# A change to a kernel

A Trainium2 kernel in Tile. Each change is traced through the code before it is run; then its result is given, and at the end why.

## The inputs

From the reference program:

~~~python
D_MODEL = 4096
BATCH = 1
SEQ = 256
DEPTH = 1
HEAD_DIM = 128
DILATED_GROUPS = ((128, 1), (512, 4), (2048, 16))
N_GROUPS = len(DILATED_GROUPS)
HEADS_PER_GROUP = D_MODEL // 512
N_HEADS = HEADS_PER_GROUP * N_GROUPS
QKV_WIDTH = N_HEADS * HEAD_DIM
ATTN_WIDTH = HEADS_PER_GROUP * HEAD_DIM
FOURIER_WIDTH = D_MODEL // 2
FOURIER_GROUPS = 8
FOURIER_GROUP_DIM = FOURIER_WIDTH // FOURIER_GROUPS
N_BRANCHES = 2
ROPE_THETA = 10000.0
NORM_EPS = 1e-6
NEG_INF = -1e30
IN_SPLITS = (QKV_WIDTH, QKV_WIDTH, QKV_WIDTH, ATTN_WIDTH, FOURIER_WIDTH, FOURIER_WIDTH, N_BRANCHES * D_MODEL)
IN_WIDTH = sum(IN_SPLITS)
kernel_name = "hybrid_dilated_attn_fnet_gated_block"
_drawn_inputs = setup_inputs
def setup_inputs(seed: int = 0) -> dict:
    key = jax.random.key(seed)
    ks = jax.random.split(key, 9)
    f32 = jnp.float32
    x = jax.random.normal(ks[0], (BATCH, SEQ, D_MODEL), f32)
    norm_gain = 1.0 + 0.02 * jax.random.normal(ks[1], (DEPTH, D_MODEL), f32)
    w_in = jax.random.normal(ks[2], (DEPTH, D_MODEL, IN_WIDTH), f32) * D_MODEL ** -0.5
    gate_bias = 0.01 * jax.random.normal(ks[3], (DEPTH, N_BRANCHES * D_MODEL), f32)
    w_branch_attn = jax.random.normal(ks[4], (DEPTH, ATTN_WIDTH, D_MODEL), f32) * ATTN_WIDTH ** -0.5
    w_branch_fourier = jax.random.normal(ks[5], (DEPTH, FOURIER_WIDTH, D_MODEL), f32) * FOURIER_WIDTH ** -0.5
    w_out = jax.random.normal(ks[6], (DEPTH, D_MODEL, D_MODEL), f32) * D_MODEL ** -0.5
    final_norm_gain = 1.0 + 0.02 * jax.random.normal(ks[7], (D_MODEL,), f32)
    return {"x": x, "norm_gain": norm_gain, "w_in": w_in, "gate_bias": gate_bias,
            "w_branch_attn": w_branch_attn, "w_branch_fourier": w_branch_fourier,
            "w_out": w_out, "final_norm_gain": final_norm_gain}
def setup_inputs(seed=0):
    import zlib
    import numpy as np
    out = dict(_drawn_inputs(seed))
    spreads = {}
    factors = {'norm_gain': 8.0, 'gate_bias': 41.931, 'final_norm_gain': 7.981}
    for name, (base, spread) in spreads.items():
        noise = np.random.default_rng([zlib.crc32(name.encode()), seed]).standard_normal(out[name].shape)
        drawn = base * np.exp(spread * noise) if base else spread * noise
        out[name] = __import__('jax').numpy.asarray(drawn.astype(out[name].dtype))
    for name, factor in factors.items():
        out[name] = (out[name] * factor).astype(out[name].dtype)
    return out
~~~

## The kernel

This version passes the check below. Parts that the changes do not touch are left out, as marked.

~~~python
from contextlib import ExitStack
import numpy as np
import concourse.bass as bass
import concourse.tile as tile
from concourse import mybir
from concourse._compat import with_exitstack
from concourse.masks import make_identity
F32 = mybir.dt.float32
F32R = mybir.dt.float32r
AF = mybir.ActivationFunctionType
ALU = mybir.AluOpType
AX = mybir.AxisListType
PSUM = bass.MemoryType.PSUM
P = 128
D = 4096
SEQ = 256
NT = SEQ // P
KT = D // P
CW = 512
DH = 128
HPG = 8
NG = 3
HC = CW // DH
KEYS = ((0, 256), (256, 384), (384, 512))
# ... lines 25 to 37 stand in the diff
Q0, K0, V0, ZA0, U0, ZF0, G0 = 0, 3072, 6144, 9216, 10240, 12288, 14336
class InOrder:
    def __init__(self, tc, engine):
        self.tc, self.engine = tc, engine
    def __getattr__(self, name):
        f = getattr(self.engine, name)
# ... lines 44 to 49 stand in the diff
        self.gen, self.urgent, self.after = gen, urgent, list(after)
        self.run(now)
    def run(self, now):
        try:
            self.cost, delay = next(self.gen)
        except StopIteration:
            return False
        self.ready = now + delay
        return True
@with_exitstack
def hybrid_block(ctx: ExitStack, tc: tile.TileContext, x, norm_gain, w_in, gate_bias, w_attn,
                 w_four, w_out, final_gain, rope, mask, dft, out):
    nc = tc.nc
    x = x[0]
    w_in, w_attn, w_four, w_out = w_in[0], w_attn[0], w_four[0], w_out[0]
    pe, dve, act, sp = (InOrder(tc, e) for e in (nc.tensor, nc.vector, nc.scalar, nc.sync))
    def pool(stack, name, bufs=1, **kw):
        return stack.enter_context(tc.tile_pool(name=name, bufs=bufs, **kw))
    const = pool(ctx, "const")
    wpool = pool(ctx, "wpool")
    lhs = pool(ctx, "lhs")
    small = pool(ctx, "small", bufs=4)
    ps_mm = pool(ctx, "ps_mm", space=PSUM)
    ps_s = pool(ctx, "ps_s", bufs=2, space=PSUM)
    ps_t = pool(ctx, "ps_t", bufs=2, space=PSUM)
    dram = pool(ctx, "dram", space=bass.MemoryType.DRAM)
    ident = const.tile([P, P], F32, name="ident")
    make_identity(nc, ident)
    idle = const.tile([P, 1], F32, name="idle")
# ... lines 79 to 84 stand in the diff
        t = Task(task, urgent, clock.now, after)
        if urgent:
            tasks.insert(sum(u.urgent for u in tasks), t)
        else:
            tasks.append(t)
        return t
    def finish(these):
        while any(t in tasks for t in these):
            for t in list(these):
                finish(t.after)
                if t in tasks and not t.run(clock.now):
# ... lines 96 to 102 stand in the diff
                others += 1
                if others > ABREAST:
                    break
            if any(u in tasks for u in t.after):
                continue
            while t.ready <= clock.now and (t.cost <= clock.credit or clock.credit >= CAP):
                clock.credit -= t.cost
                if not t.run(clock.now):
                    tasks.remove(t)
                    break
    def split(src, hi, lo):
        act.activation(hi, src, AF.Copy)
        dve.tensor_tensor(lo, src, hi.bitcast(F32), op=ALU.subtract)
    def rows(a, t, s):
        return a.rearrange("(m q) d -> q m d", q=2)[t, :, s]
    def blocks(a):
        return a.rearrange("p (b k) -> p b k", k=P)
    def rstd_of(out, ssq):
        for _ in rstd_stages(out, ssq):
            pass
    def rstd_stages(out, ssq):
        n = ssq.shape[1]
        var, std, r, t = (small.tile([P, n], F32, name=f"{v}{n}") for v in ("var", "std", "r", "nt"))
        dve.tensor_scalar(var, ssq, 1.0 / D, EPS, op0=ALU.mult, op1=ALU.add)
        yield 0.0, 1
# ... lines 128 to 130 left out
        if n == 1:
            dve.scalar_tensor_tensor(t, r, var, r, op0=ALU.mult, op1=ALU.mult)
# ... lines 133 to 135 left out
        dve.tensor_scalar(t, t, -0.5, 1.5, op0=ALU.mult, op1=ALU.add)
        dve.tensor_mul(out, r, t)
    def splitting(src, hi, lo):
        yield 0.0, 1
        act.activation(hi, src, AF.Copy)
        yield 0.06 + 0.00104 * src.free_size(), 1
        dve.tensor_tensor(lo, src, hi.bitcast(F32), op=ALU.subtract)
    def flip(dst, src, part=None):
        for i in range(0, P, 32) if part is None else [part * 32]:
            for j in range(0, P, 32):
                dve.transpose(dst[i:i + 32, :, j:j + 32], src[j:j + 32, :, i:i + 32])
    def flipped(dst, src):
        n = src.shape[1]
        for part in range(0, 4, 4 // n):
            yield 16 // n * (0.065 + 0.0345 * n), 0
            for p in range(part, part + 4 // n):
                flip(dst, src, p)
    turns = {}
    spare = []
    def turn(name, shape, dtype):
        n = turns[name] = turns.get(name, -1) + 1
        pools = [wpool] * 3 + (spare if name != "wt" else [])
        return pools[n % len(pools)].tile(shape, dtype, name=f"{name}{n % len(pools)}")
    def gemm(accs, hi, lo, w, c0, lag=0, during=None, loading=None, at=None):
        nk = w.shape[0] // P
        wv = w[:, c0:c0 + CW].rearrange("(k p) n -> p k n", p=P)
        wt = None
        steps = []
        def load(k):
            nonlocal wt
            if k >= nk:
                return
            if k % WG == 0:
                wt = turn("wt", [P, WG, CW], F32)
                n = WG if loading is None or k else WS
                for q in range(0, WG, n):
                    sp.dma_start(wt[:, q:q + n, :], wv[:, k + q:k + q + n, :])
                if loading is not None:
                    loading(k)
            wh = turn("wh", [P, WS, CW], F32R)
            wl = turn("wl", [P, WS, CW], F32R)
            split(wt[:, k % WG:k % WG + WS, :], wh, wl)
            steps.append((wh, wl))
        def multiply(i, j, t):
            if not 0 <= i < len(steps):
                return
            wh, wl = steps[i]
            k = i * WS + j
            a, b = hi[:, k, t * P:(t + 1) * P], lo[:, k, t * P:(t + 1) * P]
            pe.matmul(accs[t], a, wh[:, j, :], start=(k == 0), stop=False)
            pe.matmul(accs[t], a, wl[:, j, :], start=False, stop=False)
            pe.matmul(accs[t], b, wh[:, j, :], start=False, stop=(k == nk - 1))
        load(0)
        if during is not None:
            during(-WS)
        for i in range(nk // WS + lag):
            load((i + 1) * WS)
            if during is not None:
                during(i * WS)
            if at is not None and i == at[0]:
                at[1]()
            step()
            for j in range(WS):
                for t in range(NT):
                    multiply(i - lag * t, j, t)
    users = [[], []]
    def new_accs():
# ... lines 203 to 215 stand in the diff
    nc.gpsimd.dma_start(gr, norm_gain[0].rearrange("(k p) -> k p", p=P))
    XW = WG * P
    NX = D // XW
    xt = [[xp.tile([P, XW], F32, name=f"xt{t}{i}") for i in range(NX)] for t in range(NT)]
    def x_load(i):
        s = slice(i * XW, (i + 1) * XW)
        for t in range(NT):
            sp.dma_start(xt[t][i], rows(x, t, s))
    def x_loads(k):
        for i in {0: (1,), WG: (2,), 2 * WG: range(3, NX)}.get(k, ()):
            x_load(i)
    gc = xp.tile([P, KT], F32, name="gc")
    def gain_transposed():
        gt = ps_s.tile([P, CW], F32, name="sc")
        pe.transpose(gt[:, :KT], gr, ident[:KT, :KT])
        dve.tensor_copy(gc, gt[:, :KT])
    def x_transposed(k):
        pt = ps_t.tile([P, 2, SEQ], F32, name="pt")
        for j in range(2):
            for t in range(NT):
                pe.transpose(pt[:, j, t * P:(t + 1) * P], xt[t][(k + j) // WG][:, (k + j) % WG * P:((k + j) % WG + 1) * P], ident)
        if k == 0:
            gain_transposed()
        for j in range(2):
            g = gc[:, k + j:k + j + 1]
            act.activation(h_hi[:, k + j, :], pt[:, j, :], AF.Copy, scale=g)
            dve.scalar_tensor_tensor(h_lo[:, k + j, :], pt[:, j, :], g, h_hi[:, k + j, :].bitcast(F32),
                                     op0=ALU.mult, op1=ALU.subtract)
    XA = 4
    x_load(0)
    x_transposed(0)
    def x_ahead(k):
        if k + XA < KT:
            x_transposed(k + XA)
    xsq = xp.tile([P, NT, NX], F32, name="xsq")
    rstd_x = const.tile([P, NT], F32, name="rstd_x")
# ... lines 252 to 258 stand in the diff
        yield 1.0, 1
        ssq = small.tile([P, NT], F32, name="xssq")
        dve.reduce_sum(ssq, xsq, axis=AX.X)
        yield from rstd_stages(rstd_x, ssq)
    def silu(dst, ps, r):
        yield 0.0, 0
# ... lines 265 to 297 stand in the diff
        rope_t = ap.tile([P, NT, 2, DH], F32, name="rope_t")
        nc.gpsimd.dma_start(rope_t, rope.rearrange("(t p) s d -> p t s d", p=P))
        mask_t = ap.tile([P, NT, NS], F32, name="mask_t")
        nc.gpsimd.dma_start(mask_t, mask.rearrange("(t p) k -> p t k", p=P))
        def rotated(accs, qT):
            m1s = []
            for t in range(NT):
                v = accs[t].rearrange("p (h d) -> p h d", h=HC)
                m1 = at.tile([P, HC, DH], F32, name="m1")
                m2 = at.tile([P, HC, DH], F32, name="m2")
                yield 1.5, 0
                dve.scalar_tensor_tensor(m1, v, rstd[t], rope_t[:, t, 0:1, :].to_broadcast([P, HC, DH]),
                                         op0=ALU.mult, op1=ALU.mult)
                for lo, hi in ((0, DH // 2), (DH // 2, DH)):
                    dve.scalar_tensor_tensor(m2[:, :, lo:hi], v[:, :, DH - hi:DH - lo], rstd[t],
                                             rope_t[:, t, 1:2, lo:hi].to_broadcast([P, HC, DH // 2]),
                                             op0=ALU.mult, op1=ALU.mult)
                yield 0.6, 0
                dve.tensor_add(m1, m1, m2)
                m1s.append(m1)
            for t in range(NT):
                yield from flipped(qT[:, :, t * P:(t + 1) * P], m1s[t])
        def values(accs, v):
            for t in range(NT):
                yield 0.0, 0
                act.activation(v[:, t, :], accs[t], AF.Copy, scale=rstd[t])
        def attend(half, j, t, qs, ks, vs):
            yield 0.1, 0
            sc = ps_s.tile([P, NS], F32, name="sc")
            for g, (c0, c1) in enumerate(KEYS):
                own = slice(0, SEQ) if g == 0 else slice(t * P, (t + 1) * P)
                pe.matmul(sc[:, c0:c1], qs[g][:, j, t * P:(t + 1) * P], ks[g][:, j, own], start=True, stop=True)
            yield 1.5, LEAD
            sm = at.tile([P, NS], F32, name="sm")
            dve.tensor_tensor(sm, sc, mask_t[:, t, :], op=ALU.add)
            mx = small.tile([P, 1], F32, name="mx")
            dve.reduce_max(mx, sm, axis=AX.X)
            nm = small.tile([P, 1], F32, name="nm")
            dve.tensor_scalar(nm, mx, -SCALE, None, op0=ALU.mult)
            den = small.tile([P, 1], F32, name="den")
            e = at.tile([P, NS], F32, name="pe")
            yield 0.0, 1
            act.activation(e, sm, AF.Exp, bias=nm, scale=SCALE, accum_out=den)
            yield 0.1, 1
            rden = small.tile([P, 1], F32, name="rden")
            dve.reciprocal(rden, den)
            eT = at.tile([P, 4, P], F32, name="pT")
            yield from flipped(eT, blocks(e))
            yield 0.0, 1
            po = ps_t.tile([P, CW], F32, name="pt")
            for b, (g, kt) in enumerate(((0, 0), (0, 1), (1, t), (2, t))):
                pe.matmul(po[:, :DH], eT[:, b, :], vs[g][:, kt, j * DH:(j + 1) * DH], start=(b == 0), stop=(b == 3))
            yield 0.3, LEAD
# ... lines 351 to 358 stand in the diff
                for name, c0, fill, shape in (("q", Q0, rotated, [P, HC, SEQ]), ("k", K0, rotated, [P, HC, SEQ]),
                                              ("v", V0, values, [P, NT, CW])):
                    accs = new_accs()
                    gemm(accs, h_hi, h_lo, w_in, c0 + g * 1024 + half * CW)
                    got[name, g] = qp.tile(shape, F32, tag="qkv", name=name)
# ... lines 364 to 374 stand in the diff
    a_hi = br.tile([P, HPG, SEQ], F32R, name="a_hi")
    a_lo = br.tile([P, HPG, SEQ], F32R, name="a_lo")
# ... lines 377 to 384 stand in the diff
                    s = slice(2 * i, 2 * i + 2)
# ... lines 386 to 492 stand in the diff
        bp = pool(st, "bp", bufs=2)
        def scale_attn(ga, pa):
            for t in range(NT):
                yield 0.75, 0
                dve.tensor_mul(ga[:, t, 0, :], ga[:, t, 0, :], pa[t])
        def merge(c, ga, pf):
            for t in range(NT):
                yield 0.75, 0
                dve.tensor_mul(ga[:, t, 1, :], ga[:, t, 1, :], pf[t])
        def transpose(c, ga):
            for t in range(NT):
                m = bp.tile([P, CW], F32, name="m")
                yield 0.6, 0
                dve.tensor_add(m, ga[:, t, 1, :], ga[:, t, 0, :])
                mT = bp.tile([P, 4, P], F32, name="mT")
                yield from flipped(mT, blocks(m))
                yield from splitting(mT, m_hi[:, 4 * c:4 * c + 4, t * P:(t + 1) * P], m_lo[:, 4 * c:4 * c + 4, t * P:(t + 1) * P])
        before, merging = [], []
        for c in range(8):
            if c > 1:
                finish(before)
            before, ga = merging, bp.tile([P, NT, 2, CW], F32, name="ga")
            for i in range(2):
                nc.gpsimd.dma_start(ga[:, :, i, :], gates_d[:, :, i * D + c * CW:i * D + (c + 1) * CW].rearrange("t p n -> p t n"))
            accs = new_accs()
            gemm(accs, a_hi, a_lo, w_attn, c * CW)
            use(scale_attn(ga, accs))
            accs = new_accs()
            gemm(accs, y_hi, y_lo, w_four, c * CW)
            merging = [spawn(transpose(c, ga), False, use(merge(c, ga, accs)))]
        first = new_accs()
        gemm(first, m_hi, m_lo, w_out, 0, at=(10, lambda: finish(merging)))
    br_stack.close()
    with ExitStack() as st:
        op = pool(st, "op")
        RW = 2 * CW
        res = [[op.tile([P, RW], F32, name=f"res{t}{i}") for i in range(D // RW)] for t in range(NT)]
        parts = op.tile([P, NT, 8], F32, name="fparts")
        fgs = [op.tile([P, CW], F32, name=f"fg{c % 2}") for c in range(8)]
        more = [pool(st, f"spare{i}") for i in range(LAG - 1)]
        def add(c, accs):
            s = slice(c * CW, (c + 1) * CW)
            sp.dma_start(fgs[c], final_gain[None, s].to_broadcast([P, CW]))
            if c % 2 == 0:
                for t in range(NT):
                    sp.dma_start(res[t][c // 2], rows(x, t, slice(c * CW, c * CW + RW)))
            yield 0.0, 0
            for t in range(NT):
# ... lines 541 to 544 left out
                act.activation(junk, rt, AF.Square, accum_out=parts[:, t, c:c + 1])
                yield 0.6, 0
                dve.tensor_mul(rt, rt, fgs[c])
        def last(accs, t):
# ... lines 549 to 552 left out
            act.activation(junk, rt, AF.Square, accum_out=parts[:, t, 7:8])
            yield 1.0, 0
            ssq = small.tile([P, 1], F32, name="ssq")
            dve.reduce_sum(ssq, parts[:, t, :], axis=AX.X)
            r = small.tile([P, 1], F32, name="rstd_o")
            rstd_of(r, ssq)
            for n, (c0, c1) in enumerate(((0, 256), (256, 1024), (1024, 2048), (2048, 3072), (3072, 3584), (3584, 4096))):
                o = res[t][c0 // RW][:, c0 % RW:(c1 - 1) % RW + 1]
                if c0 == 7 * CW:
                    dve.scalar_tensor_tensor(o, o, r, fgs[7], op0=ALU.mult, op1=ALU.mult)
                elif n % 2:
                    act.activation(o, o, AF.Copy, scale=r)
                else:
                    dve.tensor_scalar(o, o, r, None, op0=ALU.mult)
                sp.dma_start(rows(out[0], t, slice(c0, c1)), o)
        use(add(0, first))
        for c in range(1, 7):
            accs = new_accs()
            if c == 6:
                spare.extend(more)
            gemm(accs, m_hi, m_lo, w_out, c * CW)
            use(add(c, accs))
        accs = new_accs()
        sp.dma_start(fgs[7], final_gain[None, 7 * CW:].to_broadcast([P, CW]))
        gemm(accs, m_hi, m_lo, w_out, 7 * CW, LAG, at=(KT // WS, lambda: finish([spawn(last(accs, 0))])))
        finish(list(tasks))
        finish([spawn(last(accs, 1))])
def _constants():
    pos = np.arange(SEQ)
    half = DH // 2
    inv = np.float32(10000.0) ** (-np.arange(half, dtype=np.float32) * np.float32(2.0 / DH))
    ang = (pos.astype(np.float32)[:, None] * inv.astype(np.float32)[None, :]).astype(np.float64)
    cos, sin = np.cos(ang), np.sin(ang)
    rope = np.stack([np.concatenate([cos, cos], 1), np.concatenate([-sin, sin], 1)], 1).astype(np.float32)
    order = np.arange(SEQ).reshape(P, NT).T.reshape(-1)
    d = pos[:, None] - pos[None, :]
# ... lines 589 to 598 stand in the diff
_OUTS = [((1, SEQ, D), "float32")]
def kernel(**inputs):
    import concourse.bacc as _bacc
    from concourse.bass_utils import run_bass_kernel_spmd as _run
    nc = _bacc.Bacc("TRN2", target_bir_lowering=False, num_devices=1)
    arrays, args = {}, []
    given = {name: np.ascontiguousarray(inputs[name]) for name in _INS} | _constants()
    for name, a in given.items():
        arrays[f"in_{name}_dram"] = a
        args.append(nc.dram_tensor(f"in_{name}_dram", a.shape, mybir.dt.from_np(a.dtype), kind="ExternalInput").ap())
    for i, (shape, dtype) in enumerate(_OUTS):
        args.append(nc.dram_tensor(f"out_{i}_dram", shape, mybir.dt.from_np(np.dtype(dtype)), kind="ExternalOutput").ap())
    with tile.TileContext(nc) as tc:
        hybrid_block(tc, *args)
    r = _run(nc, [arrays], core_ids=[0])
    return r.results[0]["out_0_dram"]
~~~

## The check

Each version is built for the chip and then run in the instruction-level simulator with its race detector on. The run must end, and the outputs must be finite and agree with the reference within bounds. A version can fail by a data race, a semaphore race, a deadlock, NaN or inf, wrong values, a read of memory that it has not written, or a refusal by the build. The simulator fills memory that was never written with NaN and refuses most reads of bytes that still belong to an earlier tile. Tile gives a tile its slot at its first write; tiles of one tag take their slots in the order in which the code first writes them, while other ready work may be reordered; a deadlock over slots is found when the kernel is built.

## Change 1, to the kernel above

~~~diff
--- before.py
+++ after.py
@@ -25,13 +25,14 @@
 NS = 512
 EPS = 1e-6
 SCALE = DH ** -0.5
-FW = SEQ // 4 + 1
+FW = P + 1
+UK = 16
 WG = 4
 WS = 2
 LAG = 5
-GA = 4
-GF = (), (8,), (9,), (10, 11, 12)
+GA = (1, 3)
 BUDGET = 1.35
+BUDGET_U = 0.9
 CAP = 1.5
 ABREAST = 2
 LEAD = 3
@@ -44,6 +45,7 @@
         return lambda *a, **k: self.tc.keep_in_program_order(f(*a, **k))
 class Clock:
     now = 0
+    budget = BUDGET
     credit = 0.0
 class Task:
     def __init__(self, gen, urgent, now, after):
@@ -79,6 +81,7 @@
     dve.memset(idle, 0.0)
     act.activation(idle, idle, AF.Copy)
     gates_d = dram.tile([NT, P, 2 * D], F32, name="gates_d")
+    y_d = dram.tile([NT, P, 4 * CW], F32, name="y_d")
     tasks = []
     clock = Clock()
     def spawn(task, urgent=True, after=()):
@@ -96,7 +99,7 @@
                     tasks.remove(t)
     def step():
         clock.now += 1
-        clock.credit = min(clock.credit + BUDGET, CAP)
+        clock.credit = min(clock.credit + clock.budget, CAP)
         others = 0
         for t in list(tasks):
             if not t.urgent:
@@ -203,13 +206,12 @@
         n = turns["acc"] = turns.get("acc", -1) + 1
         finish(users[n % 2])
         return [ps_mm.tile([P, CW], F32, name=f"acc{n % 2}{t}") for t in range(NT)]
-    def use(task):
-        users[turns["acc"] % 2] = [spawn(task)]
+    def use(task, after=()):
+        users[turns["acc"] % 2] = [spawn(task, after=after)]
         return users[turns["acc"] % 2]
     h_hi = lhs.tile([P, KT, SEQ], F32R, tag="l_hi", name="h_hi")
     h_lo = lhs.tile([P, KT, SEQ], F32R, tag="l_lo", name="h_lo")
-    szp = ctx.enter_context(tc.tile_pool(name="szp", bufs=1))
-    sz = szp.tile([P, NT, 2 * CW], F32, tag="sz", name="sz")
+    gp = pool(ctx, "gp")
     xs = ctx.enter_context(ExitStack())
     xp = pool(xs, "xp")
     gr = xp.tile([KT, P], F32, name="gr")
@@ -252,7 +254,7 @@
     rstd = [rstd_x[:, t:t + 1] for t in range(NT)]
     def norms():
         for i in range(NX):
-            yield BUDGET, 0
+            yield 0.5, 0
             for t in range(NT):
                 junk = xp.tile([P, XW], F32, name="junk")
                 act.activation(junk, xt[t][i], AF.Square, accum_out=xsq[:, t, i:i + 1])
@@ -265,33 +267,226 @@
         act.activation(dst, ps, AF.Sigmoid, scale=r)
         yield 0.75, 1
         dve.scalar_tensor_tensor(dst, ps, r, dst, op0=ALU.mult, op1=ALU.mult)
+    def gate(c, accs):
+        bias = gp.tile([P, CW], F32, name="bias")
+        nc.gpsimd.dma_start(bias, gate_bias[0:1, c * CW:(c + 1) * CW].to_broadcast([P, CW]))
+        for t in range(NT):
+            sg = gp.tile([P, CW], F32, name="sg", bufs=2)
+            yield 0.75, 0
+            dve.scalar_tensor_tensor(sg, accs[t], rstd[t], bias, op0=ALU.mult, op1=ALU.add)
+            yield 0.0, 1
+            act.activation(sg, sg, AF.Sigmoid)
+            nc.gpsimd.dma_start(gates_d[t, :, c * CW:(c + 1) * CW], sg)
+    gated = [0]
+    def gates(n, after=(), **kw):
+        for _ in range(n):
+            c = gated[0]
+            gated[0] += 1
+            accs = new_accs()
+            gemm(accs, h_hi, h_lo, w_in, G0 + c * CW, **kw)
+            use(gate(c, accs), after)
+    fo = ctx.enter_context(ExitStack())
+    U = {}
+    HK = KT // 2
+    def folding():
+        fp = U["fp"] = pool(fo, "fp")
+        U["ft"] = pool(fo, "ft")
+        spare.append(pool(fo, "spare_u"))
+        dft_t = fp.tile([P, 906], F32, name="dft_t")
+        nc.gpsimd.dma_start(dft_t, dft)
+        U["ct"], U["st"], U["at"] = (dft_t[:, 130 * i:130 * (i + 1)] for i in range(3))
+        U["cc"], U["sc"] = dft_t[:, 390:390 + SEQ], dft_t[:, 390 + SEQ:390 + 2 * SEQ]
+        U["sgn"] = dft_t[:, 902:903]
+        U["hi"] = fp.tile([P, HK, 2, P], F32R, name="f_hi")
+        U["lo"] = fp.tile([P, HK, 2, P], F32R, name="f_lo")
+        U["h128"] = fp.tile([P, KT], F32, name="h128")
+        U["rows"] = fp.tile([P, SEQ], F32, name="rows")
+        U["ea"] = [fp.tile([P, 2, 2, FW], F32, name=f"ea{c}") for c in range(4)]
+        U["od"] = [fp.tile([P, 2, P], F32, name=f"od{c}") for c in range(4)]
+        U["z"] = fp.tile([P, 2, P], F32, name="z")
+        for a in [U["z"], *U["od"]]:
+            nc.gpsimd.memset(a, 0.0)
+        U["norm"] = spawn(norm_rows(), False)
+        U["fold"] = [spawn(fold(b), False, [U["norm"]]) for b in range(HK // 4)]
+    def norm_rows():
+        ones = U["ft"].tile([P, P], F32, name="ones")
+        nc.gpsimd.memset(ones, 1.0)
+        dg = U["ft"].tile([P, NT, P], F32, name="dg")
+        yield 0.0, 0
+        for t in range(NT):
+            act.activation(dg[:, t, :], ident, AF.Copy, scale=rstd[t])
+        yield 0.0, 1
+        sc = ps_s.tile([P, CW], F32, name="sc")
+        for t in range(NT):
+            pe.matmul(sc[:, t * P:(t + 1) * P], ones, dg[:, t, :], start=True, stop=True)
+        yield 0.0, 1
+        act.activation(U["rows"], sc[:, :SEQ], AF.Copy)
+    def fold(b):
+        s = slice(4 * b, 4 * b + 4)
+        d = slice(4 * b % HK, 4 * b % HK + 4)
+        M = P // 2
+        yield 2.4, 0
+        f = U["ft"].tile([P, 4, SEQ], F32, name="f")
+        dve.tensor_tensor(f, h_hi[:, s, :].bitcast(F32), h_lo[:, s, :].bitcast(F32), op=ALU.add)
+        dve.tensor_tensor(f, f, U["rows"][:, None, :].to_broadcast([P, 4, SEQ]), op=ALU.mult)
+        yield 1.5, 0
+        e = U["ft"].tile([P, 4, 2, P], F32, name="e")
+        for i, op in enumerate((ALU.add, ALU.subtract)):
+            dve.tensor_tensor(e[:, :, i, 1:M], f[:, :, 1:M], f[:, :, P - 1:M:-1], op=op)
+            dve.tensor_tensor(e[:, :, i, M:P], f[:, :, P:P + M], f[:, :, SEQ - 1:P + M - 1:-1], op=op)
+        for i in range(2):
+            act.activation(e[:, :, i, 0:1], f[:, :, 0:1], AF.Copy)
+        act.activation(U["h128"][:, s], f[:, :, M], AF.Copy)
+        yield 0.0, 0
+        act.activation(U["hi"][:, d], e, AF.Copy)
+        yield 1.1, 1
+        dve.tensor_tensor(U["lo"][:, d], e, U["hi"][:, d].bitcast(F32), op=ALU.subtract)
+    usteps = [(half, c, half * HK + 2 * j) for half in range(2) for c in range(4) for j in range(HK // 2)]
+    hooks, raws, parts, uacc, mixing = [0], {}, {}, {}, []
+    def u_load(n):
+        if n < len(usteps):
+            half, c, k = usteps[n]
+            raws[n] = U["fp"].tile([P, 2, CW], F32, name=f"wu{n % 2}")
+            c0 = U0 + c * CW
+            sp.dma_start(raws[n], w_in[k * P:(k + 2) * P, c0:c0 + CW].rearrange("(k p) n -> p k n", p=P))
+    def u_sums(n):
+        half, c, k = usteps[n]
+        finish([U["fold"][k // 4]])
+        w = raws[n].rearrange("p k (g i) -> p k g i", g=2)
+        o = parts[n] = U["fp"].tile([P, 2, 2, P - 1], F32, name="wo")
+        near, far = w[:, :, :, 1:P], w[:, :, :, SEQ - 1:P:-1]
+        for j in range(2):
+            dve.tensor_tensor(o[:, j], near[:, j], far[:, j], op=ALU.subtract)
+            dve.tensor_tensor(near[:, j], near[:, j], far[:, j], op=ALU.add)
+        for j in range(2):
+            e, row, a = w[:, j, :, 0:FW], U["h128"][:, k + j:k + j + 1], U["ea"][c][:, 1]
+            if k + j == 0:
+                dve.tensor_scalar(a, e, row, None, op0=ALU.mult)
+            else:
+                dve.scalar_tensor_tensor(a, e, row, a, op0=ALU.mult, op1=ALU.add)
+    def u_split(n):
+        w, o = raws.pop(n).rearrange("p k (g i) -> p k g i", g=2), parts[n]
+        uh, ul = (turn(v, [P, WS, CW], F32R) for v in ("wh", "wl"))
+        for src, s in ((w[:, :, :, 0:FW], slice(0, 2 * FW)), (o, slice(2 * FW, CW))):
+            for j in range(2):
+                h, l = (a[:, j, s].rearrange("p (g i) -> p g i", g=2) for a in (uh, ul))
+                act.activation(h, src[:, j], AF.Copy)
+                dve.tensor_tensor(l, src[:, j], h.bitcast(F32), op=ALU.subtract)
+        parts[n] = uh, ul
+    def u_multiply(n):
+        half, c, k0 = usteps[n]
+        uh, ul = parts.pop(n)
+        if k0 % HK == 0:
+            uacc[0] = [ps_t.tile([P, CW], F32, name="pt") for _ in range(2)]
+        for j in range(2):
+            k = k0 % HK + j
+            for i, s in enumerate((slice(0, 2 * FW), slice(2 * FW, CW))):
+                a, b = U["hi"][:, k, i, :], U["lo"][:, k, i, :]
+                out_ = uacc[0][i][:, 0:s.stop - s.start]
+                pe.matmul(out_, a, uh[:, j, s], start=(k == 0), stop=False)
+                pe.matmul(out_, a, ul[:, j, s], start=False, stop=False)
+                pe.matmul(out_, b, uh[:, j, s], start=False, stop=(k == HK - 1))
+        if half == 0 and c == 3 and k0 % 4 == 2:
+            U["fold"].append(spawn(fold(HK // 4 + k0 // 4), False))
+        if k0 % HK == HK - 2:
+            e = uacc[0][0][:, 0:2 * FW].rearrange("p (g i) -> p g i", g=2)
+            o = uacc[0][1][:, 0:CW - 2 * FW].rearrange("p (g i) -> p g i", g=2)
+            for dst, src in ((U["ea"][c][:, 0], e), (U["od"][c][:, :, 1:P], o)):
+                if half == 0:
+                    act.activation(dst, src, AF.Copy)
+                else:
+                    dve.tensor_tensor(dst, dst, src, op=ALU.add)
+            if half == 1:
+                mixing.append(spawn(mix(c), False, zf_made[c]))
+    def u_hook(k):
+        if k < 0:
+            return
+        h = hooks[0]
+        hooks[0] += 1
+        n, i = h // 3, h % 3
+        if i == 0:
+            if 0 < n <= len(usteps):
+                u_multiply(n - 1)
+            if n < len(usteps):
+                u_sums(n)
+        elif n < len(usteps):
+            if i == 1:
+                u_split(n)
+            else:
+                u_load(n + 2)
+    zfs, zf_made = {}, {}
+    def zf_of(c, accs):
+        zf = zfs[c] = U["ft"].tile([P, NT, CW], F32, name="zf")
+        for t in range(NT):
+            yield from silu(zf[:, t, :], accs[t], rstd[t])
+    def mix(c):
+        M = P // 2
+        for g in range(2):
+            ea, od, z = U["ea"][c], U["od"][c], U["z"]
+            yield 0.0, 1
+            act.activation(z[:, :, 0:1], ea[:, :, g, P:FW], AF.Copy)
+            yield 0.0, 1
+            sc = ps_s.tile([P, CW], F32, name="sc")
+            for o, terms in ((0, ((ea[:, 0, g, 0:P], U["ct"]), (ea[:, 1, g, 0:P], U["at"]))),
+                             (130, ((od[:, g, :], U["st"]), (z[:, 0, :], U["ct"]), (z[:, 1, :], U["at"])))):
+                for i, (a, b) in enumerate(terms):
+                    pe.matmul(sc[:, o:o + 130], a, b, start=(i == 0), stop=(i == len(terms) - 1))
+            yield 0.0, LEAD
+            xs_ = U["ft"].tile([P, 2, NT, P], F32, name="xs_")
+            for i in range(2):
+                r = sc[:, 130 * i:130 * i + FW]
+                act.activation(xs_[:, i, 0, 0:M], r[:, 0:M], AF.Copy)
+                act.activation(xs_[:, i, 1, 0:M], r[:, M + 1:FW], AF.Copy)
+                scale = {"scale": U["sgn"]} if i else {}
+                act.activation(xs_[:, i, 0, M:P], r[:, M:0:-1], AF.Copy, **scale)
+                act.activation(xs_[:, i, 1, M:P], r[:, P:M:-1], AF.Copy, **scale)
+            yield 0.0, 1
+            ys = ps_s.tile([P, CW], F32, name="sc")
+            for t in range(NT):
+                for i, b in enumerate(("cc", "sc")):
+                    pe.matmul(ys[:, t * SEQ:(t + 1) * SEQ], xs_[:, i, t, :], U[b], start=(i == 0), stop=(i == 1))
+            yield 0.7, LEAD
+            y = U["ft"].tile([P, NT, SEQ], F32, name="y")
+            dve.tensor_tensor(y, ys.rearrange("p (t n) -> p t n", t=NT), zfs[c][:, :, g * SEQ:(g + 1) * SEQ], op=ALU.mult)
+            n0 = c * CW + g * SEQ
+            nc.gpsimd.dma_start(y_d[:, :, n0:n0 + SEQ].rearrange("t p n -> p t n"), y)
+    accs = new_accs()
+    gated[0] = 1
+    gemm(accs, h_hi, h_lo, w_in, G0, during=x_ahead, loading=x_loads)
+    normed = spawn(norms())
+    use(gate(0, accs), [normed])
+    def x_done():
+        finish([normed])
+        xs.close()
+        folding()
+    gates(1, at=(8, x_done))
+    u_load(0)
+    u_load(1)
+    clock.budget = BUDGET_U
+    for kind in "ggggggzgzzgz":
+        if kind == "g":
+            gates(1, during=u_hook)
+        else:
+            c = len(zf_made)
+            accs = new_accs()
+            gemm(accs, h_hi, h_lo, w_in, ZF0 + c * CW, during=u_hook)
+            zf_made[c] = use(zf_of(c, accs))
+    clock.budget = BUDGET
     def silu_za(c, accs):
-        if c == 0:
-            yield from norms()
         for t in range(NT):
             yield from silu(sz[:, t, c * CW:(c + 1) * CW], accs[t], rstd[t])
-    def gates(tiles, chunks):
-        def gate(c, accs):
-            bias, _ = tiles()
-            nc.gpsimd.dma_start(bias, gate_bias[0:1, c * CW:(c + 1) * CW].to_broadcast([P, CW]))
-            for t in range(NT):
-                _, sg = tiles()
-                yield 0.75, 0
-                dve.scalar_tensor_tensor(sg, accs[t], rstd[t], bias, op0=ALU.mult, op1=ALU.add)
-                yield 0.0, 1
-                act.activation(sg, sg, AF.Sigmoid)
-                nc.gpsimd.dma_start(gates_d[t, :, c * CW:(c + 1) * CW], sg)
-        for c in chunks:
-            accs = new_accs()
-            gemm(accs, h_hi, h_lo, w_in, G0 + c * CW)
-            use(gate(c, accs))
+    def mixed():
+        finish(mixing)
+        spare.clear()
+        fo.close()
     for c in range(2):
         accs = new_accs()
-        gemm(accs, h_hi, h_lo, w_in, ZA0 + c * CW, **(dict(during=x_ahead, loading=x_loads) if c == 0 else {}))
+        gemm(accs, h_hi, h_lo, w_in, ZA0 + c * CW, **(dict(during=lambda k: u_hook(k) if k == 0 else None, at=(14, mixed)) if c == 0 else {}))
+        if c == 0:
+            szp = pool(ctx, "szp")
+            sz = szp.tile([P, NT, 2 * CW], F32, name="sz")
         use(silu_za(c, accs))
-    xs.close()
     with ExitStack() as st:
-        gp = pool(st, "gp", bufs=2)
         ap = pool(st, "ap")
         at = pool(st, "at", bufs=2)
         qp = pool(st, "qp", bufs=9)
@@ -351,8 +546,6 @@
             h = half * HC + j
             oz = sz[:, t, h * DH:(h + 1) * DH]
             dve.scalar_tensor_tensor(oz, po[:, :DH], rden, oz, op0=ALU.mult, op1=ALU.mult)
-        def gate_tiles():
-            return gp.tile([P, CW], F32, name="bias"), gp.tile([P, CW], F32, name="sg")
         for half in range(2):
             got, made = {}, []
             for g in range(NG):
@@ -364,11 +557,7 @@
                     made += use(fill(accs, got[name, g]))
             heads = [spawn(attend(half, j, t, *([got[n, g] for g in range(NG)] for n in "qkv")), False, made)
                      for j in range(HC) for t in range(NT)]
-            gates(gate_tiles, range(GA * half, GA * half + GA))
-            if half == 1:
-                zf_first = new_accs()
-                gemm(zf_first, h_hi, h_lo, w_in, ZF0)
-                finish(list(tasks))
+            gates(GA[half])
             finish(heads)
     br_stack = ctx.enter_context(ExitStack())
     br = pool(br_stack, "br")
@@ -377,8 +566,7 @@
     y_hi = br.tile([P, 16, SEQ], F32R, name="y_hi")
     y_lo = br.tile([P, 16, SEQ], F32R, name="y_lo")
     with ExitStack() as st:
-        fp = pool(st, "fp")
-        ft = pool(st, "ft", bufs=2)
+        ft = pool(st, "ft2", bufs=2)
         def attn_transposed():
             for t in range(NT):
                 for i in range(4):
@@ -386,107 +574,25 @@
                     aT = ft.tile([P, 2, P], F32, name="yT")
                     yield from flipped(aT, blocks(sz[:, t])[:, s, :])
                     yield from splitting(aT, a_hi[:, s, t * P:(t + 1) * P], a_lo[:, s, t * P:(t + 1) * P])
-        flat = spawn(attn_transposed(), False)
-        dft_t = fp.tile([P, NT, 2 * FW], F32, name="dft_t")
-        nc.gpsimd.dma_start(dft_t, dft.rearrange("t p k -> p t k"))
-        H = SEQ // 4
-        def zf_of(accs, zf):
-            for t in range(NT):
-                yield from silu(zf[:, t, :], accs[t], rstd[t])
-        def u_of(accs, u):
-            for t in range(NT):
-                yield 0.0, 0
-                act.activation(u[:, t].rearrange("p (g q) i -> p g q i", q=2),
-                               accs[t].rearrange("p (g i q) -> p g q i", g=2, q=2), AF.Copy, scale=rstd[t])
-        def over_tokens(u, ab, d, ps):
-            yield 0.0, 1
-            pt = ps.tile([P, CW], F32, name="pt" if ps is ps_t else "sc")
-            for t in range(NT):
-                pe.matmul(pt[:, 2 * FW * t:2 * FW * (t + 1)], u[:, t, d, :], dft_t[:, t, :], start=True, stop=True)
-            yield 0.0, LEAD
-            eo = ft.tile([P, 2, 2, FW], F32, name="eo")
-            act.activation(eo.rearrange("p t s k -> p (t s k)"), pt[:, :4 * FW], AF.Copy)
-            def part(t, s, back):
-                k = eo[:, t, s, H:0:-1] if back else eo[:, t, s, 0:H]
-                return k.rearrange("p (m q) -> p m q", q=2)
-            def place(s, i):
-                o = ab[:, d, s, :].rearrange("p (q m) -> p m q", q=2)
-                return o[:, i * H // 2:(i + 1) * H // 2, :]
-            yield 1.1, 1
-            for s in range(2):
-                dve.tensor_add(place(s, 0), part(0, s, False), part(1, s, False))
-                dve.tensor_sub(place(s, 2), part(0, s, False), part(1, s, False))
-                dve.tensor_sub(place(s, 1), part(s, s, True), part(1 - s, s, True))
-            dve.tensor_add(place(0, 3), part(0, 0, True), part(1, 0, True))
-            dve.scalar_tensor_tensor(place(1, 3), part(0, 1, True), -1.0, part(1, 1, True),
-                                     op0=ALU.mult, op1=ALU.subtract)
-        def over_channels(zf, ab, c, gi, t, ps):
-            yield 0.0, 1
-            pt = ps.tile([P, CW], F32, name="pt" if ps is ps_t else "sc")
-            for q in range(2):
-                for s in range(2):
-                    k = (q * 2 + s) * FW
-                    pe.matmul(pt[:, k:k + FW], ab[:, gi * 2 + q, s, t * P:(t + 1) * P],
-                              dft_t[:, q, s * FW:(s + 1) * FW], start=True, stop=True)
-            yield 0.0, LEAD
-            eo = ft.tile([P, 2, 2, FW], F32, name="eo")
-            act.activation(eo.rearrange("p t s k -> p (t s k)"), pt[:, :4 * FW], AF.Copy)
-            yield 1.3, 1
-            lo = ft.tile([P, 2, FW], F32, name="lo")
-            dve.tensor_add(lo, eo[:, 0], eo[:, 1])
-            hi = ft.tile([P, 2, FW], F32, name="hi")
-            dve.tensor_sub(hi, eo[:, 0], eo[:, 1])
-            y = ft.tile([P, SEQ], F32, name="y")
-            dve.tensor_sub(y[:, 0:H], lo[:, 0, 0:H], lo[:, 1, 0:H])
-            dve.tensor_add(y[:, 2 * H - 1:H - 1:-1], hi[:, 0, 1:FW], hi[:, 1, 1:FW])
-            dve.tensor_sub(y[:, 2 * H:3 * H], hi[:, 0, 0:H], hi[:, 1, 0:H])
-            dve.tensor_add(y[:, 4 * H - 1:3 * H - 1:-1], lo[:, 0, 1:FW], lo[:, 1, 1:FW])
-            dve.tensor_mul(y, y, zf[:, t, gi * SEQ:(gi + 1) * SEQ])
-            yT = ft.tile([P, 2, P], F32, name="yT")
-            yield from flipped(yT, blocks(y))
-            b = c * 4 + gi * 2
-            yield from splitting(yT, y_hi[:, b:b + 2, t * P:(t + 1) * P], y_lo[:, b:b + 2, t * P:(t + 1) * P])
-        def abreast(a, b):
-            live = [[g, *next(g)] for g in (a, b)]
-            while live:
-                for l in list(live):
-                    yield l[1], l[2] if l is live[0] else 0
-                    try:
-                        l[1:] = next(l[0])
-                    except StopIteration:
-                        live.remove(l)
-        sums = {}
-        def tokens_in(u, c):
-            ab = sums[c] = ft.tile([P, 4, 2, SEQ], F32, name="ab", bufs=1)
-            for d in (0, 2):
-                yield from abreast(over_tokens(u, ab, d, ps_t), over_tokens(u, ab, d + 1, ps_s))
-        def channels_of(c, zf):
-            for gi in range(2):
-                yield from abreast(over_channels(zf, sums[c], c, gi, 0, ps_t), over_channels(zf, sums[c], c, gi, 1, ps_s))
-        first, second, older, count = [], [], [], [0]
-        def late_tiles():
-            count[0] += 1
-            return z2[:, count[0] % 2], z2[:, 2 + count[0] % 3]
-        for c in range(4):
-            accs = zf_first if c == 0 else new_accs()
-            if c > 0:
-                gemm(accs, h_hi, h_lo, w_in, ZF0 + c * CW)
-            finish(older)
-            zf = ft.tile([P, NT, CW], F32, name="zf")
-            ready = use(zf_of(accs, zf))
-            accs = new_accs()
-            gemm(accs, h_hi, h_lo, w_in, U0 + c * CW)
-            finish(first)
-            u = ft.tile([P, NT, 4, P], F32, name="u", bufs=1)
-            older, last_use = second, use(u_of(accs, u))
-            first = [spawn(tokens_in(u, c), False, ready + last_use + second)]
-            second = [spawn(channels_of(c, zf), False, first)]
-            if c == 1:
-                finish([flat])
-                z2 = szp.tile([P, 8, CW], F32, tag="sz", name="z2")
-            gates(late_tiles, GF[c])
-        finish(second)
-    gates(late_tiles, range(13, 16))
+        def y_transposed():
+            for c in range(4):
+                yb = ft.tile([P, NT, CW], F32, name="yb")
+                nc.gpsimd.dma_start(yb, y_d[:, :, c * CW:(c + 1) * CW].rearrange("t p n -> p t n"))
+                for i in range(2):
+                    yield 0.0, 4 if i == 0 else 1
+                    pt = ps_t.tile([P, 2, SEQ], F32, name="pt")
+                    for j in range(2):
+                        for t in range(NT):
+                            b = (2 * i + j) * P
+                            pe.transpose(pt[:, j, t * P:(t + 1) * P], yb[:, t, b:b + P], ident)
+                    k = 4 * c + 2 * i
+                    yield 0.0, LEAD
+                    act.activation(y_hi[:, k:k + 2, :], pt, AF.Copy)
+                    yield 0.7, 1
+                    dve.tensor_tensor(y_lo[:, k:k + 2, :], pt, y_hi[:, k:k + 2, :].bitcast(F32), op=ALU.subtract)
+        flat = [spawn(attn_transposed(), False), spawn(y_transposed(), False)]
+        gates(2)
+        finish(flat)
     m_hi = lhs.tile([P, KT, SEQ], F32R, tag="l_hi", name="m_hi")
     m_lo = lhs.tile([P, KT, SEQ], F32R, tag="l_lo", name="m_lo")
     with ExitStack() as st:
@@ -589,10 +695,18 @@
     masks = [np.where(ok, 0.0, -1e30)[order][:, order] for ok in (np.abs(d) <= 64, d % 4 == 0, d % 16 == 0)]
     own = [np.concatenate([m[:P, :P], m[P:, P:]], 0) for m in masks[1:]]
     mask = np.concatenate([masks[0]] + own, 1).astype(np.float32)
-    a = 2 * np.pi * ((order[:, None] * np.arange(FW)[None, :]) % SEQ) / SEQ
-    dft = np.concatenate([np.cos(a), np.sin(a)], 1) / 16.0
+    half = SEQ // 2
+    s_in = np.concatenate([np.arange(0, half, 2), np.arange(1, half, 2)])
+    s_out = np.concatenate([np.arange(0, half + 1, 2), np.arange(1, half, 2), [0]])
+    a = 2 * np.pi * ((s_in[:, None] * s_out[None, :]) % SEQ) / SEQ
+    b = 2 * np.pi * ((np.arange(half)[:, None] * pos[None, :]) % SEQ) / SEQ
+    turned = -np.sin(b)
+    turned[0] = (-1.0) ** pos
+    alternate = np.broadcast_to((-1.0) ** s_out, a.shape)
+    dft = np.concatenate([np.cos(a), np.sin(a), alternate, np.cos(b), turned], 1) / 16.0
     dft[np.abs(dft) < 1e-12] = 0.0
-    dft = dft.astype(np.float32).reshape(NT, P, 2 * FW)
+    sign = np.where(np.arange(half) == 0, 1.0, -1.0)
+    dft = np.concatenate([dft, np.repeat(sign[:, None], 4, 1)], 1).astype(np.float32)
     rope = rope[order]
     return {"c_rope": rope, "c_mask": mask, "c_dft": dft}
 _INS = ["x", "norm_gain", "w_in", "gate_bias", "w_branch_attn", "w_branch_fourier", "w_out", "final_norm_gain"]
~~~

### Trace

1. The diff, in order.
 - Constants: FW becomes 129, GA becomes (1, 3), BUDGET_U = 0.9 is added, and `Clock` gains a `budget`.
 - `y_d` is a new DRAM tile [NT, P, 2048].
 - `use` takes `after`; `gp` moves to the outer stack, with `bias` (1 slot) and `sg` (2 slots). `szp` moves later.
 - `norms` costs less per step.
 - New: `gate`/`gates`, `folding` (pools `fp`, `ft`, `spare_u`), `norm_rows`, `fold`, the `u_*` hooks, `zf_of`, `mix`, and the loop over "ggggggzgzzgz".
 - `mixed` closes `fo` at step 14 of the first ZA product. Attention loses its gate tiles.
 - The Fourier part becomes `y_transposed`, which reads `y_d`. The host table becomes [128, 906].

2. Index shapes. In `u_sums`, `near` is 1..127 and `far` is 255..129, 127 elements each. `e` has 129 columns. 2*129 = 258 and 512-258 = 254 = 2*127, so both halves of `uh` are filled. In `fold`, `f[:, :, P - 1:M:-1]` is 127..65, 63 elements against 1:64, and 255..192 is 64 elements against 64:128. The table is 3*130 + 2*256 + 4 = 906 columns. These close.

3. First reads. `ea[c][:, 1]` is accumulated from k = 0, where `if k + j == 0: dve.tensor_scalar(a, e, row, ...)` overwrites it. `ea[c][:, 0]` and `od` are copied at half 0. `od` column 0 and the rest of `z` are memset. `h128` is written by `fold` before `finish([U["fold"][k // 4]])` returns. No unwritten read is found.

4. PSUM. `acc` takes 4 banks, `ps_s` 2 and `ps_t` 2, so 8. `uacc` holds both `pt` slots; x transposes have ended by then and `mix` uses `sc`. Two open groups lie in two banks, so the first-matmul clearing that the Trainium skill's PSUM page describes does not cross between them. Closed.

5. Space while folding, in bytes per partition.
 - `fp`: 3648 + 32768 + 128 + 1024 + 8320 + 4096 + 1024 + 8192 + 2048 = 61248.
 - `ft`: 512 + 1024 + 3*4096 + 2*2048 = 17920.
 - `spare_u` 8192, `wpool` 49152, `lhs` 65536, `gp` 6144, `const` about 576, `small` about 15 tags * 128 = 1920.
 - It fits narrowly.

6. Hook counts. Each product calls `u_hook` 16 times with k >= 0, so 12 products give hooks 0..191 and the ZA product gives hook 192. There are 64 `usteps`; `u_multiply(n)` runs at hook 3(n+1), and the last, n = 63, at hook 192. The counts agree.

7. When `mix(c)` is spawned. Half 1 of c ends with n = 39 + 8c, multiplied at hook 120 + 24c: hooks 120, 144, 168, 192. These are product 7 step 8, product 9 step 0, product 10 step 8, and the ZA product step 0. The z products are 6, 8, 9 and 11, so `zf_made[c]` exists each time. No KeyError.

8. Slots of `zf`. `U["ft"] = pool(fo, "ft")` has bufs=1, and `zf = zfs[c] = U["ft"].tile([P, NT, CW], F32, name="zf")` uses one tag. Can `zf_of(c+1)` write before `mix(c)` has made its last read? For c = 0: `mix(0)` spawns at clock T. Its delays per g are 1+1+3+1+3 = 9, so it ends near T+18. `zf_of(1)` is spawned after product 8, at T+24. This pair closes.

9. For c = 1: products 8 and 9 are both z. Let T be the clock at the end of product 8. `zf_of(1)` is spawned at T and `mix(1)` at T, in product 9 before its first `step()`. `zf_of(1)` needs T+1, T+2 and T+3. `mix(1)` waits for it by `after`, so its first piece is at T+3; g = 0 ends at T+12 at the latest guess.

10. Step 9's figure is corrected by listing: T+3 `z`, T+4 `sc`, T+7 `xs_`, T+8 `ys`, T+11 `y` of g = 0, then T+12, T+13, T+16, T+17 and T+20 for g = 1. Even with no wait for `after`, the end could not precede T+18.

11. Product 9 ends at T+16 and `zf_of(2)` is spawned there, urgent, so it stands before `mix(1)` in `tasks`. At T+17 it issues `act.activation(dst, ps, AF.Sigmoid, scale=r)`, the first write of the third `zf`. At T+18 it issues `dve.scalar_tensor_tensor(dst, ps, r, dst, ...)`. Only at T+20 does `mix(1)` issue `dve.tensor_tensor(y, ..., zfs[c][:, :, g * SEQ:(g + 1) * SEQ], op=ALU.mult)` with g = 1, a read of the second `zf`.

12. Does anything force `mix(1)` out sooner? `new_accs()` for product 10 finishes only `users` of the other parity, which is `zf_of(1)`. `u_sums` finishes only folds. `finish(mixing)` stands in `mixed`, at the ZA product. Nothing does.

13. The cycle. The ACT sigmoid into the third `zf` needs the one slot, which is freed by the T+20 DVE read. That read stands behind the T+18 DVE instruction, because `dve` is an `InOrder` wrapper calling `keep_in_program_order`. The T+18 instruction needs the sigmoid. The three wait on each other on every schedule.

14. Remaining. For c = 2, `mix(2)` has 24 steps before `zf_of(3)`, so it closes. In the ZA product `wh` turn 303 (288 earlier turns plus load 15) gives 303 % 4 = 3, a `spare_u` tile. `load` precedes `at[1]()` at i = 14, so `fo.close()` comes before the i = 15 matmuls that read it. What the builder makes of that is not settled by the printed lines. `y_transposed` reads `y_d` after `finish(mixing)` has issued all four writes.

15. Weighing. The `zf` slot cycle is certain and rests on printed lines: one slot, two consecutive z products, and 18 steps of delay in `mix` against 16 steps per product. The late read of a closed pool is second and less certain in form. The forecast is a slot deadlock, found when the kernel is built.

Verdict before the run: it deadlocks (chance of passing: 6 in 100).

### Result

The version deadlocked.

~~~text
DeadlockException: Deadlock detected!
Tile bias_10307 (needed by I-10308, InstDMACopy from kernel.py::272) is waiting for a slot of tag 'bias' (without tag= or offset=, a tile's tag is its name) of pool 'gp' (bufs=1); all of that tag's slots are held by bias_6102.
Tile zf_5625 (needed by I-5648, InstActivation from kernel.py::45) is waiting for a slot of tag 'zf' (without tag= or offset=, a tile's tag is its name) of pool 'ft' (bufs=1); all of that tag's slots are held by zf_5128.
Tile wu0_5759 (needed by I-5760, InstDMACopy from kernel.py::45) is waiting for a slot of tag 'wu0' (without tag= or offset=, a tile's tag is its name) of pool 'fp' (bufs=1); all of that tag's slots are held by wu0_5571.
If the tiles on a line above must be live at the same time, raise bufs= for their tag or give some of them another tag.
  line 725, in kernel: with tile.TileContext(nc) as tc:
~~~

## Trying a fix

Steps 9 to 13 found it: zf_5625 is the third `zf`, zf_5128 the second, still owed the g = 1 read of `mix(1)`. The `bias` and `wu0` lines appear to follow from the stuck DVE queue. Issuing that read before `zf_of(2)` is spawned needs no space; step 14's early `fo.close()` moves too.

~~~diff
--- before.py
+++ after.py
@@ -471,4 +471,5 @@
             accs = new_accs()
             gemm(accs, h_hi, h_lo, w_in, ZF0 + c * CW, during=u_hook)
+            finish(mixing)
             zf_made[c] = use(zf_of(c, accs))
     clock.budget = BUDGET
@@ -479,9 +480,9 @@
         finish(mixing)
         spare.clear()
-        fo.close()
     for c in range(2):
         accs = new_accs()
         gemm(accs, h_hi, h_lo, w_in, ZA0 + c * CW, **(dict(during=lambda k: u_hook(k) if k == 0 else None, at=(14, mixed)) if c == 0 else {}))
         if c == 0:
+            fo.close()
             szp = pool(ctx, "szp")
             sz = szp.tile([P, NT, 2 * CW], F32, name="sz")
~~~

`finish(mixing)` issues both `zfs[1]` reads before the sigmoid into the third `zf`, so the slot's release depends only on earlier work. A second 4096-byte slot would give 214784 by step 5's sum, above about 212,800; this adds none. Closing `fo` after the first ZA product keeps turn 303's tile in an open pool through its matmuls. Later phases, never reached by the failing schedule, and the new transform's values remain the risk. Chance of passing: 80 in 100.

The patched version deadlocked.

~~~text
DeadlockException: Deadlock detected!
Tile bias_13640 (needed by I-13641, InstDMACopy from kernel.py::272) is waiting for a slot of tag 'bias' (without tag= or offset=, a tile's tag is its name) of pool 'gp' (bufs=1); all of that tag's slots are held by bias_10307.
Tile wt1_10634 (needed by I-10635, InstDMACopy from kernel.py::45) is waiting for a slot of tag 'wt1' (without tag= or offset=, a tile's tag is its name) of pool 'wpool' (bufs=1); all of that tag's slots are held by wt1_10537.
Tile pe_10355 (needed by I-10384, InstActivation from kernel.py::45) is waiting for a slot of tag 'pe' (without tag= or offset=, a tile's tag is its name) of pool 'at' (bufs=2); all of that tag's slots are held by pe_10318, pe_10347.
[cut]
~~~

### A second try, on top of the first

No line names `zf` any more and the schedule reaches attention, so that fault is gone and one it hid shows; the message is cut. Tag `pe` has two slots, held by pe_10318 and pe_10347, while a third head needs pe_10355. `GA = (1, 3)` leaves half 0 one gate product, 16 steps, where four stood, so several heads remain at `finish(heads)`. That call runs every remaining head in rotation, unlike `step()`, which admits `ABREAST` = 2. The third `Exp` needs a flip of the first `e`; in DVE order that flip follows the third `reciprocal`, which needs this `Exp`'s `den`. The `bias` and `wt1` lines appear to follow. The repair here keeps at most two heads live at a time; finishing them in pairs retains `GA` and the space.

~~~diff
--- before.py
+++ after.py
@@ -560,5 +560,6 @@
                      for j in range(HC) for t in range(NT)]
             gates(GA[half])
-            finish(heads)
+            for n in range(0, len(heads), ABREAST):
+                finish(heads[n:n + ABREAST])
     br_stack = ctx.enter_context(ExitStack())
     br = pool(br_stack, "br")
~~~

Each call now rotates at most two heads. A head left half issued by `step()` either belongs to the pair or waits with one `e` slot while the earlier head ends, so no third `e` is written early. The same holds for half 1, and no space is added. The y transposes, the gate order and the transform's values have not yet been exercised, and the cut message may name more. Chance of passing: 80 in 100.

The patched version passed the check.

The run confirms that both deadlocks are gone and the outputs agree; the patched version was not run on a chip. The patch cures both faults. By step 10's list the g = 0 read of `zfs[1]` is issued at T+11 already, so of the two reads `finish(mixing)` itself issues only that of g = 1. It gives up the step delays left in `mix(1)` at the end of product 9, and any rotation of more than two heads in `finish(heads)`, where `finish` itself has no limit. The need of the moved `fo.close()` is not proven.

## Why change 1 failed

The rule for both faults comes from the code: a wrapped engine keeps program order, so a slot's last read must be issued before any instruction on that engine that depends on the next write into the slot.

For `zf`, the earlier kernel had `ft` with `bufs=2` and `finish(older)` before each new tile. `finish(mixing)` restores that order with one slot.

For the `e` tiles of attention, two slots carry two heads. One head's pieces cost 0.1 + 1.5 + 0.1 + 4 * 0.812 + 0.3 = 5.25, so eight cost about 42. Four gate products gave 64 steps at 1.35, or 86.4 of credit; one product gives 21.6, so about half the heads or more are still unissued at `finish(heads)`. Half 1 was protected too, by four products and the first ZF product. Pairs bring back the limit that `step()` applies.

On a chip. The build stops while the instructions are being ordered, so no program exists and nothing reaches a chip.

The trace in hindsight. The forecast of a slot deadlock over `zf` was right; steps 11 to 13 decided it. Step 9's "g = 0 ends at T+12 at the latest guess" was a guess; step 10's list gives T+11. Step 14 is false in "all four writes": `mix` issues one `y_d` DMA for each of two g, so eight for four c. The trace missed the second deadlock: step 1 lists GA as (1, 3) and "Attention loses its gate tiles", but no step counts the heads left at `finish(heads)`. The space sum, 210688, recounts, and the patched version adds nothing to it. The patched version closes `fo` after the product, so its run does not settle step 14's doubt over the closed `spare_u` tile.

To carry over. When a tile gets fewer slots, its reader becomes a delayed task, or the steps that used to drain such tasks are cut, count in clock steps whether the last read, or anything it needs, stands on an in-order engine behind the next write into that slot or behind an instruction that depends on that write. Count also how many tasks a forced finish rotates against the slots of their tags.
